# A change to a kernel

A Trainium2 kernel in Tile for eight cores. Each change is traced through the code before it is run; then its result is given, and at the end why.

## The reference

~~~python
import jax, jax.numpy as jnp
from jax import lax
import numpy as np
D_MODEL = 1024
BATCH = 1
SEQ = 512
DEPTH = 2
N_MIXERS = 2
N_A = (DEPTH + 1) // 2
N_B = DEPTH // 2
D_FF = 2816
LRU_WIDTH = D_MODEL
LRU_HEADS = 16
LRU_HEAD_DIM = LRU_WIDTH // LRU_HEADS
LRU_C = 8.0
CONV_WIDTH = 4
SG_WIDTH = D_MODEL
SG_HEADS = 8
SG_HEAD_DIM = SG_WIDTH // SG_HEADS
CHUNK = 128
NORM_EPS = 1e-6
kernel_name = "hybrid_rglru_chunked_gmlp_macaron"
def rms_norm(x, g):
    xf = x.astype(jnp.float32)
    y = xf * lax.rsqrt(jnp.mean(xf * xf, axis=-1, keepdims=True) + NORM_EPS)
    return (y * g.astype(jnp.float32)).astype(x.dtype)
def swiglu(x, w_in, w_out):
    g, u = jnp.split(x @ w_in, 2, axis=-1)
    return (jax.nn.silu(g) * u) @ w_out
def causal_depthwise_conv(x, w, b):
    k_width = w.shape[0]
    s = x.shape[1]
    xp = jnp.pad(x, ((0, 0), (k_width - 1, 0), (0, 0)))
    out = b + xp[:, 0:s] * w[0]
    for k in range(1, k_width):
        out = out + xp[:, k:k + s] * w[k]
    return out
def block_diag_linear(x, w, b):
    bsz, s, _ = x.shape
    h, dh, _ = w.shape
    xh = x.reshape(bsz, s, h, dh)
    return (jnp.einsum('bshi,hij->bshj', xh, w) + b).reshape(bsz, s, h * dh)
def rg_lru(x, w_a, b_a, w_x, b_x, lam):
    f32 = jnp.float32
    xf = x.astype(f32)
    gate_a = jax.nn.sigmoid(block_diag_linear(xf, w_a.astype(f32), b_a.astype(f32)))
    gate_x = jax.nn.sigmoid(block_diag_linear(xf, w_x.astype(f32), b_x.astype(f32)))
    log_a = -LRU_C * gate_a * jax.nn.softplus(-lam.astype(f32))
    a = jnp.exp(log_a)
    mult = jnp.sqrt(-jnp.expm1(2.0 * log_a))
    bx = xf * gate_x * mult
    def combine(left, right):
        a_l, b_l = left
        a_r, b_r = right
        return a_l * a_r, a_r * b_l + b_r
    _, h = lax.associative_scan(combine, (a, bx), axis=1)
    return h.astype(x.dtype)
def recurrent_mixer(x, w_in, conv_w, conv_b, gate_a_w, gate_a_b, gate_x_w, gate_x_b, lam, w_out):
    y, r = jnp.split(x @ w_in, 2, axis=-1)
    y = jax.nn.gelu(y)
    r = causal_depthwise_conv(r, conv_w, conv_b)
    h = rg_lru(r, gate_a_w, gate_a_b, gate_x_w, gate_x_b, lam)
    return (y * h) @ w_out
def spatial_gating_mixer(x, w_in, v_norm, w_s, b_s, w_out):
    bsz, s, _ = x.shape
    u, v = jnp.split(jax.nn.gelu(x @ w_in), 2, axis=-1)
    v = rms_norm(v, v_norm)
    h, p, _ = w_s.shape
    c = v.shape[-1] // h
    vc = v.reshape(bsz, s // p, p, h, c)
    causal = jnp.tril(jnp.ones((p, p), dtype=bool))
    ws = jnp.where(causal[None], w_s, jnp.zeros_like(w_s))
    sg = jnp.einsum('hpq,bnqhc->bnphc', ws, vc) + b_s.T[:, :, None]
    sg = sg.reshape(bsz, s, h * c)
    return (u * sg) @ w_out
def setup_float32(seed: int = 0) -> dict:
    key = jax.random.key(0)
    ks = jax.random.split(key, 32)
    f32 = jnp.float32
    def nrm(k, shape, fan_in):
        return jax.random.normal(k, shape, f32) * (fan_in ** -0.5)
    def gain(k, shape):
        return 1.0 + 0.05 * jax.random.normal(k, shape, f32)
    def small(k, shape):
        return 0.01 * jax.random.normal(k, shape, f32)
    x = jax.random.normal(ks[0], (BATCH, SEQ, D_MODEL), f32)
    a0 = jax.random.uniform(ks[14], (N_A, LRU_WIDTH), f32, 0.9, 0.999)
    p0 = a0 ** (1.0 / LRU_C)
    rec_lambda = jnp.log(p0) - jnp.log1p(-p0)
    return {
        "x": x,
        "ffn1_norm": gain(ks[1], (DEPTH, D_MODEL)),
        "ffn1_w_in": nrm(ks[2], (DEPTH, D_MODEL, 2 * D_FF), D_MODEL),
        "ffn1_w_out": nrm(ks[3], (DEPTH, D_FF, D_MODEL), D_FF),
        "mix_norm": gain(ks[4], (DEPTH, D_MODEL)),
        "ffn2_norm": gain(ks[5], (DEPTH, D_MODEL)),
        "ffn2_w_in": nrm(ks[6], (DEPTH, D_MODEL, 2 * D_FF), D_MODEL),
        "ffn2_w_out": nrm(ks[7], (DEPTH, D_FF, D_MODEL), D_FF),
        "rec_w_in": nrm(ks[8], (N_A, D_MODEL, 2 * LRU_WIDTH), D_MODEL),
        "rec_conv_w": nrm(ks[9], (N_A, CONV_WIDTH, LRU_WIDTH), CONV_WIDTH),
        "rec_conv_b": small(ks[10], (N_A, LRU_WIDTH)),
        "rec_gate_a_w": nrm(ks[11], (N_A, LRU_HEADS, LRU_HEAD_DIM, LRU_HEAD_DIM), LRU_HEAD_DIM),
        "rec_gate_a_b": small(ks[12], (N_A, LRU_HEADS, LRU_HEAD_DIM)),
        "rec_gate_x_w": nrm(ks[13], (N_A, LRU_HEADS, LRU_HEAD_DIM, LRU_HEAD_DIM), LRU_HEAD_DIM),
        "rec_gate_x_b": small(ks[15], (N_A, LRU_HEADS, LRU_HEAD_DIM)),
        "rec_lambda": rec_lambda,
        "rec_w_out": nrm(ks[16], (N_A, LRU_WIDTH, D_MODEL), LRU_WIDTH),
        "sg_w_in": nrm(ks[17], (N_B, D_MODEL, 2 * SG_WIDTH), D_MODEL),
        "sg_v_norm": gain(ks[18], (N_B, SG_WIDTH)),
        "sg_w_s": nrm(ks[19], (N_B, SG_HEADS, CHUNK, CHUNK), CHUNK),
        "sg_b_s": 1.0 + 0.1 * jax.random.normal(ks[20], (N_B, SG_HEADS, CHUNK), f32),
        "sg_w_out": nrm(ks[21], (N_B, SG_WIDTH, D_MODEL), SG_WIDTH),
        "final_norm": gain(ks[22], (D_MODEL,)),
    }
def reference_float32(x, ffn1_norm, ffn1_w_in, ffn1_w_out, mix_norm, ffn2_norm, ffn2_w_in, ffn2_w_out,
              rec_w_in, rec_conv_w, rec_conv_b, rec_gate_a_w, rec_gate_a_b, rec_gate_x_w, rec_gate_x_b,
              rec_lambda, rec_w_out, sg_w_in, sg_v_norm, sg_w_s, sg_b_s, sg_w_out, final_norm):
    h = x
    for i in range(DEPTH):
        h = h + 0.5 * swiglu(rms_norm(h, ffn1_norm[i]), ffn1_w_in[i], ffn1_w_out[i])
        hn = rms_norm(h, mix_norm[i])
        j = i // N_MIXERS
        if i % N_MIXERS == 0:
            m = recurrent_mixer(hn, rec_w_in[j], rec_conv_w[j], rec_conv_b[j], rec_gate_a_w[j], rec_gate_a_b[j],
                                rec_gate_x_w[j], rec_gate_x_b[j], rec_lambda[j], rec_w_out[j])
        else:
            m = spatial_gating_mixer(hn, sg_w_in[j], sg_v_norm[j], sg_w_s[j], sg_b_s[j], sg_w_out[j])
        h = h + m
        h = h + 0.5 * swiglu(rms_norm(h, ffn2_norm[i]), ffn2_w_in[i], ffn2_w_out[i])
    return rms_norm(h, final_norm)
_drawn_inputs = setup_float32
def setup_float32(seed=0):
    import zlib
    import numpy as np
    out = dict(_drawn_inputs(seed))
    spreads = {}
    factors = {'rec_gate_a_b': 48.25, 'rec_gate_x_b': 32.603, 'sg_v_norm': 3.62}
    for name, (base, spread) in spreads.items():
        noise = np.random.default_rng([zlib.crc32(name.encode()), seed]).standard_normal(out[name].shape)
        drawn = base * np.exp(spread * noise) if base else spread * noise
        out[name] = __import__('jax').numpy.asarray(drawn.astype(out[name].dtype))
    for name, factor in factors.items():
        out[name] = (out[name] * factor).astype(out[name].dtype)
    return out
def setup_inputs():
    return {k: jnp.asarray(v).astype(jnp.bfloat16) for k, v in setup_float32(0).items()}
def reference(**inputs):
    out = reference_float32(**{k: v.astype(jnp.float32) for k, v in inputs.items()})
    return jax.tree.map(lambda v: v.astype(jnp.bfloat16), out)
~~~

## The kernel

This version passes the check below. Parts that the changes do not touch are left out, as marked.

~~~python
import heapq
from concourse import mybir
import concourse.bass as bass
from concourse.masks import make_identity
BF = mybir.dt.bfloat16
F32 = mybir.dt.float32
I32 = mybir.dt.int32
ALU = mybir.AluOpType
ACTF = mybir.ActivationFunctionType
AX = mybir.AxisListType
NCH = 4
T = 128
D = 1024
KT = 8
FF = 352
EPS = 1e-6
NS = 6
MAGIC = 1597063007.0
NA, NB, NK = 0.9411765, 0.4705882, 1.00173
NQ = (NK * NB) ** 0.5
RA, RB, RC = -3.1477206393832047, 4.454175598622117, 0.4335691566076589
GROUP = [list(range(8))]
ALL = ("core_a", "core_b", "hbm")
def input_shard_spec():
    return {
        "ffn1_w_out": (None, ALL, None),
        "ffn2_w_out": (None, ALL, None),
        "rec_conv_w": (None, None, ALL),
        "rec_conv_b": (None, ALL),
        "rec_gate_a_w": (None, ALL, None, None),
        "rec_gate_a_b": (None, ALL, None),
        "rec_gate_x_w": (None, ALL, None, None),
        "rec_gate_x_b": (None, ALL, None),
        "rec_lambda": (None, ALL),
        "rec_w_out": (None, ALL, None),
        "sg_v_norm": (None, ALL),
        "sg_w_s": (None, ALL, None, None),
        "sg_b_s": (None, ALL, None),
        "sg_w_out": (None, ALL, None),
    }
class Buf:
    def __init__(self, pool, tag, shape, dt, bufs):
        self.pool, self.tag, self.shape, self.dt, self.bufs = pool, tag, shape, dt, bufs
        self.t = None
    def __getitem__(self, k):
        return self.t[k]
class Corners:
    def __init__(self, bank):
        self.bank, self.free = bank, [0, 1, 2]
    def tile(self, shape, dt, **_):
        i = self.free.pop(0)
        ap = self.bank[0:shape[0], i]
        return Corner((ap if dt == F32 else ap.bitcast(dt))[:, 0:shape[1]], i)
    def give(self, t):
        self.free.append(t.i)
class Corner:
    def __init__(self, ap, i):
        self.ap, self.i = ap, i
    def __getitem__(self, k):
        return self.ap[k]
class Op:
    __slots__ = ("eng", "dur", "fn", "deps", "lat", "c", "bonus", "bufs", "end", "n", "succ", "ready", "idx", "tail", "prio", "late")
class Plan:
    AFTER = {"PE": 0.2, "ACT": 0.145, "DVE": 0.13, "POOL": 0.1, "SP": 0.0}
    ENGINES = ("PE", "ACT", "DVE", "POOL", "SP")
    TICK = 3.413
    def __init__(self, fill):
        self.ops = []
        self.fill = fill
    def op(self, eng, dur, fn, deps=(), bufs=(), lat=0.0, c=0, bonus=0.0):
        o = Op()
        o.eng, o.dur, o.fn, o.lat = eng, dur, fn, lat
        o.deps = [d for d in deps if d is not None]
        o.bufs = list(bufs)
        o.c, o.bonus = c, bonus
        o.succ = []
        o.idx = len(self.ops)
        o.late = lat > 1 and dur < 0.2 and eng == "POOL"
        for d in o.deps:
            d.succ.append(o)
        self.ops.append(o)
        return o
    def _delay(self, a, b):
        if a.eng == "PE" == b.eng:
            return 0.0
        return self.AFTER[a.eng] + a.lat
    def play(self, step, noise, emit):
# ... lines 88 to 106 left out
        while done < len(ops):
# ... lines 108 to 116 left out
            for e in self.ENGINES:
# ... lines 118 to 150 left out
                for b in o.bufs:
                    if id(b) not in taken:
                        taken.add(id(b))
                        slots[b.tag] = slots.get(b.tag, 0) + 1
                        if emit:
                            b.t = b.pool.tile(b.shape, b.dt, name=b.tag, tag=b.tag, bufs=b.bufs)
# ... lines 157 to 177 left out
    def run(self):
        tries = [(step, noise) for step in (4.0, 5.0, 6.0) for noise in range(8)]
        best = min(tries, key=lambda t: self.play(*t, False))
        return self.play(*best, True)
def kernel(tc, ins, outs):
    nc = tc.nc
    out = outs[0]
    pid = nc.sync.partition_id()
    pid_act = nc.scalar.partition_id()
    with (
        tc.sbuf_pool(name="wt", bufs=1) as wp,
        tc.sbuf_pool(name="wk", bufs=1) as wk,
        tc.psum_pool(name="ps", bufs=1) as pp,
        tc.manual_schedule(),
    ):
        build(tc, nc, ins, out, pid, pid_act, wp, wk, pp)
def build(tc, nc, ins, out, pid, pid_act, wp, wk, pp):
    act_, dve, pe, pool, sp = nc.scalar, nc.vector, nc.tensor, nc.gpsimd, nc.sync
    x0 = wp.tile([128, D], BF, name="x0")
    hn0 = wp.tile([128, KT, T], BF, name="hn0")
    n1 = wp.tile([16, 128], BF, name="n1")
    prA = wp.tile([24, 128], BF, name="prA")
    prB = wp.tile([24, 128], BF, name="prB")
    xown = wp.tile([64, D], BF, name="xown")
    warm = wp.tile([128, 512], BF, name="warm")
    dummy = wp.tile([128, 1], F32, name="dummy")
    dve.memset(warm[:], 0.0)
    dve.memset(dummy[:], 0.0)
    for hh in range(2):
        sp.dma_start(out=x0[:, hh * 512:(hh + 1) * 512], in_=ins["x"][0, 0:T, hh * 512:(hh + 1) * 512])
    act_.activation(dummy[:], dummy[:], ACTF.Silu)
    act_.dma_start(out=n1[:], in_=ins["ffn1_norm"].rearrange("l (k p) -> (l k) p", p=128))
    xr = ins["x"][0].rearrange("(c s) d -> c s d", c=NCH)
    act_.dma_start(out=xown[:], in_=xr[:, bass.ds(pid_act * 16, 16), :])
    win, wout, mwin, mwout = {}, {}, {}, {}
    for key in ("f10", "f20", "f11", "f21"):
        win[key] = wp.tile([128, KT, 2, 384], BF, name=f"wi_{key}")
        wout[key] = wp.tile([128, 3, D], BF, name=f"wo_{key}")
    for key in ("rec", "sg"):
        mwin[key] = wp.tile([128, KT, 2, 128], BF, name=f"mwi_{key}")
        mwout[key] = wp.tile([128, D], BF, name=f"mwo_{key}")
    ident = wp.tile([128, 128], BF, name="ident")
    make_identity(nc, ident[:])
    for key in ("f10", "f20", "f11", "f21"):
        dve.memset(win[key][:, :, :, FF:384], 0.0)
    paced = []
    def load(out, in_, pace=True):
        d = sp.dma_start(out=out, in_=in_)
        if pace:
            if len(paced) >= 2:
                tc.add_manual_dep(d.ins, paced[-2].ins.name, mybir.DependencyInfo(
                    mybir.DependencyClass.Sync, mybir.DependencyReason.DATA), reason="pace")
            paced.append(d)
    def load_in(key, wi, l, gu, hh, pace=True):
        src = wi[l].rearrange("(k p) f -> p k f", p=128)
        load(win[key][:, hh * 4:(hh + 1) * 4, gu, 0:FF],
             src[:, hh * 4:(hh + 1) * 4, bass.ds(pid * FF + gu * 2816, FF)], pace)
    def load_out(key, wo, l, pace=True):
        load(wout[key][:, 0:2, :], wo[l, 0:256, :].rearrange("(k p) d -> p k d", p=128), pace)
        load(wout[key][0:96, 2, :], wo[l, 256:352, :], pace)
    def load_mix(key, wi, wo):
        src = wi[0].rearrange("(k p) f -> p k f", p=128)
        for gu in range(2):
            load(mwin[key][:, :, gu, :], src[:, :, bass.ds(pid * 128 + gu * 1024, 128)])
        load(mwout[key][:], wo[0])
    def load_ffn(key, wi, wo, l, pace=True):
        for gu in range(2):
            for hh in range(2):
                load_in(key, wi, l, gu, hh, pace)
        load_out(key, wo, l, pace)
    w1i, w1o, w2i, w2o = ins["ffn1_w_in"], ins["ffn1_w_out"], ins["ffn2_w_in"], ins["ffn2_w_out"]
    load_ffn("f10", w1i, w1o, 0, False)
    load_mix("rec", ins["rec_w_in"], ins["rec_w_out"])
    load(prB[0:16, :], ins["ffn2_norm"].rearrange("l (k p) -> (l k) p", p=128))
    load(prB[16:24, :], ins["final_norm"].rearrange("(k p) -> k p", p=128))
    load_ffn("f20", w2i, w2o, 0)
    load_ffn("f11", w1i, w1o, 1)
    load_mix("sg", ins["sg_w_in"], ins["sg_w_out"])
    wsraw = wp.tile([128, 128], BF, name="wsraw")
    bs = wp.tile([1, 128], BF, name="bs")
    gv = wp.tile([128, 128], BF, name="gv")
    load(wsraw[:], ins["sg_w_s"][0, 0])
    load(bs[:], ins["sg_b_s"][0])
    load(gv[:], ins["sg_v_norm"][0:1, :].broadcast_to([128, 128]))
    load_ffn("f21", w2i, w2o, 1)
    ones = wp.tile([128, 128], BF, name="ones")
    dve.memset(ones[:], 1.0 / D)
    epst = wp.tile([128, 16], BF, name="epst")
    dve.memset(epst[:], 0.0)
    hi = 1.02519989013671875e-3
    dve.memset(epst[0:1, :], hi)
    dve.memset(epst[32:33, :], EPS * D - hi)
    gw = wp.tile([128, 256], BF, name="gw")
    dve.memset(gw[:], 0.0)
    one1 = wp.tile([1, 128], BF, name="one1")
    dve.memset(one1[:], 1.0)
    rbuf = wp.tile([128, 3 + NCH * T], BF, name="rbuf")
    dve.memset(rbuf[:, 0:3], 0.0)
    hscan = [wp.tile([128, T], F32, name=f"hs{c}") for c in range(NCH)]
    hown = [wp.tile([128, KT, 16], F32, name=f"h{c}") for c in range(NCH)]
    n1t = wp.tile([128, 16], F32, name="n1t")
    pta = wp.tile([128, 24], F32, name="pta")
    ptb = wp.tile([128, 24], F32, name="ptb")
    sp2 = wp.tile([128, 1], F32, name="sp2")
    sp2b = wp.tile([128, 1], F32, name="sp2b")
    sqb = wp.tile([128, 1], F32, name="sqb")
    dve.memset(sqb[:], -0.5 * NQ)
    rsd = [[wp.tile([128, 8, 16], F32, name=f"rsd{i}_{c}") for c in range(NCH)] for i in range(2)]
    hb = wp.tile([128, 2], F32, name="hb")
    gvh = wp.tile([128, 128], F32, name="gvh")
    wsm = wp.tile([128, 128], BF, name="wsm")
    wsT = wp.tile([128, 128], BF, name="wsT")
    cdiag = wp.tile([128, 4, 128], BF, name="cdiag")
    adst = [[wp.tile([128, 8, 128], BF, name=f"ad{s}_{c}") for c in range(NCH)] for s in range(2)]
    gdst = [[wp.tile([128, 8, 128], BF, name=f"gd{s}_{c}") for c in range(NCH)] for s in range(2)]
    odst = [gdst[(NS - 1) % 2][c][:].rearrange("p r f -> p (r f)") for c in range(NCH)]
    sdst = [wp.tile([128, 9], F32, name=f"sd_{c}") for c in range(NCH)]
    for c in range(NCH):
        dve.memset(sdst[c][:, 8:9], EPS)
    def ad(s, c):
        return adst[s % 2][c]
    def gd(s, c):
        return gdst[s % 2][c]
    shared = [t[:] for ts in adst + gdst + rsd for t in ts] + [t[:, 0:8] for t in sdst]
    with tc.collective(replica_groups=GROUP, shared_outs=shared, sems=2 * NS * NCH + 4 * NCH) as cc:
        sems = list(cc.sems)
        NROW = {"ffn1_norm": (n1t, 0), "ffn2_norm": (ptb, 0), "final_norm": (ptb, 16)}
        rows = (
            ("lam", ins["rec_lambda"][:, :]),
            ("conv_w", ins["rec_conv_w"][0]),
            ("conv_b", ins["rec_conv_b"][:, :]),
            ("ba", ins["rec_gate_a_b"].rearrange("o h d -> o (h d)")),
            ("bx", ins["rec_gate_x_b"].rearrange("o h d -> o (h d)")),
            ("mix_norm", ins["mix_norm"].rearrange("l (k p) -> (l k) p", p=128)),
        )
        row = 0
        gwr = wp.tile([128, 2, 64], BF, name="gwr")
        prA_loads = []
        bank = pp.tile([128, 4, 128], F32, name="bank")
        junk_ps = bank[:, 3]
        corners = Corners(bank)
        def fill():
            for _ in range(4):
                pe.matmul(junk_ps, warm[:, 0:128], warm[:, 0:128], start=True, stop=True)
        P = Plan(fill)
        def B(tag, shape, dt=F32, bufs=2):
            return Buf(wk, tag, shape, dt, bufs)
        def PB(tag, shape, dt=F32, bufs=2):
            return Buf(pp, tag, shape, dt, bufs)
        def col(nm, i=0):
            t, r = NROW[nm]
            return t[:, r + i:r + i + 1]
        def cols8(nm, l=0):
            t, r = NROW[nm]
            return t[:, r + 8 * l:r + 8 * l + 8]
        def send(src_ap, dst_ap, **kw):
            sem = sems.pop()
            inc = cc.remote_dma_broadcast_einops(dst_ap, src_ap, remote_sem=sem, **kw)
            cc.wait_inc(sem, inc, acquire=[dst_ap])
        def rsqrt(v, dep, p, n, c, bonus, vbufs):
            cost = 0.065 + n / 960.0
            y = B("rsy0" + str(n), [p, n], I32, 3)
            o = P.op("DVE", cost, lambda: dve.tensor_scalar(y[:], v().bitcast(I32), -0.5, MAGIC, ALU.mult, ALU.add),
                     [dep], [y] + vbufs, c=c, bonus=bonus)
# ... lines 342 to 344 left out
            o = P.op("DVE", cost, lambda: dve.tensor_tensor(t[:], yap(), yap(), ALU.mult), [o], [t, y], **kw)
            o = P.op("DVE", cost, lambda: dve.tensor_tensor(z[:], t[:], v(), ALU.mult), [o], [t, z] + vbufs, **kw)
            o = P.op("DVE", cost, lambda: dve.scalar_tensor_tensor(w[:], z[:], RA, z[:], ALU.add, ALU.mult), [o], [z, w], **kw)
            o = P.op("DVE", cost, lambda: dve.scalar_tensor_tensor(r[:], w[:], RB, yap(), ALU.add, ALU.mult), [o], [w, r, y], **kw)
# ... lines 349 to 362 left out
        ops_n1 = P.op("DVE", 0.1, lambda: dve.tensor_scalar(n1t[:], np1[:], RC, None, ALU.mult), [o], [np1], bonus=900)
        def load_op(t):
            return P.op("SP", 0.0, lambda: None, [], lat=t, bonus=1000)
# ... lines 366 to 368 left out
        bn = 50
# ... lines 370 to 372 left out
        o = P.op("DVE", 0.07, lambda: dve.scalar_tensor_tensor(v[:], ss[:, 0:1], EPS, ss[:, 1:2], ALU.add, ALU.add), osq, [ss, v], bonus=bn)
        rs, o = rsqrt(lambda: v[:], o, 128, 1, 0, bn, [v])
        o = P.op("DVE", 0.2, lambda: dve.tensor_scalar(dg[:], ident[:], rs[:], None, ALU.mult), [o], [dg, rs], bonus=bn)
        hn_ready = []
        for half in range(2):
            xp = PB("y", [128, 4, 128], F32, 3)
            def mm(xp=xp, half=half):
                for k in range(4):
                    kk = half * 4 + k
                    pe.matmul(xp[:, k, :], x0[:, kk * 128:(kk + 1) * 128], dg[:], start=True, stop=True)
            om = P.op("PE", 0.3, mm, [o], [xp, dg], bonus=bn)
            if half == 0:
                oe = P.op("DVE", 0.6, lambda xp=xp: dve.tensor_tensor(
                    hn0[:, 0:4, :], xp[:], n1t[:, 0:4].unsqueeze(2).broadcast_to([128, 4, 128]), ALU.mult),
                    [om, ops_n1], [xp], bonus=bn)
            else:
                def ev(xp=xp):
                    for k in range(4):
                        act_.activation(hn0[:, 4 + k, :], xp[:, k, :], ACTF.Copy, scale=n1t[:, 4 + k:5 + k])
# ... lines 392 to 395 left out
        def xot():
            for k in range(KT):
                pe.transpose(xo[:, k, :], xown[:, k * 128:(k + 1) * 128], ident[0:64, 0:64])
        o = P.op("PE", 0.5, xot, [ld], [xo], bonus=30)
        res_ready = [
            P.op("DVE", 0.2, lambda c=c: dve.tensor_copy(hown[c][:], xo[:, :, c * 16:(c + 1) * 16]), [o], [xo], bonus=30, c=(c - 1) % 4)
            for c in range(NCH)
        ]
        def params(raw, dst, n, lo, ng, deps):
            def cp():
                dve.tensor_scalar(dst[:, lo:lo + ng], prp[:, lo:lo + ng], RC, None, ALU.mult)
                if lo:
                    dve.tensor_copy(dst[:, 0:lo], prp[:, 0:lo])
            prp = Buf(corners, "m", [128, 24], BF, 3)
            o = P.op("PE", 0.1, lambda: pe.transpose(prp[:, 0:n], raw[0:n, :], ident[0:n, 0:n]), deps, [prp], bonus=10)
            return P.op("DVE", 0.2, cp, [o], [prp], bonus=10)
        p_ready = params(prA, pta, row, 8, 16, prA_loads + [load_op(11.5)])
        pB_ready = params(prB, ptb, 24, 0, 24, [load_op(18.0)])
        def rec_params():
            act_.activation(sp2[:], col("lam"), ACTF.Softplus, scale=-1.0)
            act_.activation(dummy[:], dummy[:], ACTF.Silu)
        osp = P.op("ACT", 2.8, rec_params, [p_ready])
        def rec_params2():
            dve.tensor_scalar(sp2b[:], sp2[:], 2.000002, None, ALU.mult)
            dve.tensor_scalar(sp2[:], sp2[:], 2.0, None, ALU.mult)
            dve.tensor_scalar(hb[:, 0:1], col("ba"), 0.5, None, ALU.mult)
            dve.tensor_scalar(hb[:, 1:2], col("bx"), 0.5, None, ALU.mult)
            for i in range(2):
                for h in range(2):
                    dve.tensor_copy(gw[h * 64:(h + 1) * 64, i * 128 + h * 64:i * 128 + (h + 1) * 64],
                                    gwr[h * 64:(h + 1) * 64, i, :])
            for j in range(4):
                dve.tensor_scalar(cdiag[:, j, :], ident[:], col("conv_w", j), None, ALU.mult)
        rec_ready = P.op("DVE", 1.5, rec_params2, [osp, load_op(13.5)] + gw_loads)
        ld = load_op(50.0)
        o = P.op("POOL", 0.4, lambda: pool.affine_select(
            out=wsm[:], in_=wsraw[:], pattern=[[-1, 128]], compare_op=ALU.is_ge, fill=0.0, base=0, channel_multiplier=1), [ld])
        wsp = Buf(corners, "m", [128, 128], BF, 3)
        o = P.op("PE", 0.1, lambda: pe.transpose(wsp[:], wsm[:], ident[:]), [o], [wsp])
        def sgp():
            dve.tensor_copy(wsT[:], wsp[:])
            dve.tensor_scalar(gvh[:], gv[:], 0.5 * RC, None, ALU.mult)
        sg_ready = P.op("DVE", 0.4, sgp, [o], [wsp])
        def rhs(s, c, k):
            if s == 0 and c == 0:
                return hn0[:, k, :]
            return gd(s - 1, c)[:].rearrange("p r (k t) -> p k r t", k=KT)[:, k]
        def out_proj(s, c, dep, a, acts, w, nk, scale, odeps=[]):
            ysend = B("ysend", [128, 8, 128], BF, 3)
            evs = []
            for half in range(2):
                y = PB("y", [128, 4, 128], F32, 3)
                def mm(half=half, y=y):
                    for m in range(4):
                        mo = (half * 4 + m) * 128
                        for k in range(nk):
                            r = 96 if k == 2 else 128
                            lhsT = w[0:r, k, mo:mo + 128] if nk > 1 else w[:, mo:mo + 128]
                            pe.matmul(y[:, m, :], lhsT, acts(k)[0:r], start=(k == 0), stop=(k == nk - 1))
                o = P.op("PE", 4 * nk * 0.067, mm, [dep] + odeps, [y, a], c=c)
                def ev(half=half, y=y):
                    yv = ysend[:].rearrange("p s (m t) -> p m s t", m=KT)
                    act_.activation(yv[:, half * 4:(half + 1) * 4], y[:].rearrange("p m (s t) -> p m s t", s=8),
                                    ACTF.Copy, scale=scale)
                evs.append(P.op("ACT", 0.48, ev, [o], [y, ysend], c=c, bonus=2))
            return P.op("POOL", 0.1, lambda: send(ysend[:], ad(s, c)[:], rearrange="R p S f -> S p R f"),
                        evs, [ysend], lat=1.5, c=c, bonus=20)
        def in_proj(s, c, deps, w, gu, m, ps, sl):
            def mm():
                for k in range(KT):
                    pe.matmul(sl(ps), w[:, k, gu, m * 128:(m + 1) * 128], rhs(s, c, k), start=(k == 0), stop=(k == KT - 1))
            return P.op("PE", KT * 0.067, mm, deps, [ps], c=c)
        def ffn(s, c, key, scale, deps, udeps=[], odeps=[]):
            w = win[key]
            g = PB("g", [128, 3, 128])
            u = PB("u", [128, 3, 128])
            og = [in_proj(s, c, deps, w, 0, m, g, lambda ps, m=m: ps[:, m, :]) for m in range(3)]
            ou = [in_proj(s, c, deps + og + udeps, w, 1, m, u, lambda ps, m=m: ps[:, m, :]) for m in range(3)]
            sg = B("sgt", [128, 3, 128], F32, 2)
            a = B("act", [128, 3, 128], BF, 2)
            o = P.op("ACT", 0.4, lambda: act_.activation(sg[:], g[:], ACTF.Silu), og, [g, sg], c=c)
            o = P.op("DVE", 0.47, lambda: dve.tensor_tensor(a[:], sg[:], u[:], ALU.mult), [o] + ou, [sg, u, a], c=c, bonus=2)
            return out_proj(s, c, o, a, lambda k: a[:, k, :], wout[key], 3, scale, odeps)
        def scaled(ps, i, s, c, deps, nm, later):
            x = B(nm + "x", [128, T])
            rs = rsd[s // 3][c][:].rearrange("p r t -> p (r t)")
            if not later:
                return x, P.op("DVE", 0.2, lambda: dve.tensor_tensor(x[:], ps[:, i, :], rs, ALU.mult), deps, [ps, x], c=c)
            raw = B(nm + "raw", [128, T])
            o = P.op("ACT", 0.16, lambda: act_.activation(raw[:], ps[:, i, :], ACTF.Copy), deps[:1], [ps, raw], c=c)
            return x, P.op("POOL", 0.41, lambda: pool.tensor_tensor(x[:], raw[:], rs, ALU.mult), [o] + deps[1:], [raw, x], c=c)
        def gelu2(x, dep, nm, odt, c):
            x2, z2, th = (B(nm + q, [128, T]) for q in ("x2", "z2", "th"))
            g2 = B(nm + "g2", [128, T], odt)
            o = P.op("ACT", 0.2, lambda: act_.activation(x2[:], x[:], ACTF.Square), [dep], [x, x2], c=c)
            o = P.op("DVE", 0.2, lambda: dve.scalar_tensor_tensor(z2[:], x2[:], 1.0 / 0.044715, x[:], ALU.add, ALU.mult), [o], [x2, z2, x], c=c)
            o = P.op("ACT", 0.2, lambda: act_.activation(th[:], z2[:], ACTF.Tanh, scale=0.7978845608028654 * 0.044715), [o], [z2, th], c=c)
            o = P.op("DVE", 0.2, lambda: dve.scalar_tensor_tensor(g2[:], th[:], 1.0, x[:], ALU.add, ALU.mult), [o], [th, x, g2], c=c)
            return g2, o
        def gelu2_pool(x, dep, nm, c):
            x2, z, z2, th, th1, g2 = (B(nm + q, [128, T]) for q in ("x2", "z", "z2", "th", "th1", "g2"))
            o = P.op("ACT", 0.2, lambda: act_.activation(x2[:], x[:], ACTF.Square), [dep], [x, x2], c=c)
            o = P.op("ACT", 0.2, lambda: act_.activation(z[:], x2[:], ACTF.Copy, scale=0.044715, bias=1.0), [o], [x2, z], c=c)
            o = P.op("POOL", 0.41, lambda: pool.tensor_tensor(z2[:], z[:], x[:], ALU.mult), [o], [z, z2, x], c=c)
            o = P.op("ACT", 0.2, lambda: act_.activation(th[:], z2[:], ACTF.Tanh, scale=0.7978845608028654), [o], [z2, th], c=c)
            o = P.op("POOL", 0.27, lambda: pool.tensor_scalar(th1[:], th[:], 1.0, 1.0, ALU.mult, ALU.add), [o], [th, th1], c=c)
            o = P.op("POOL", 0.41, lambda: pool.tensor_tensor(g2[:], th1[:], x[:], ALU.mult), [o], [th1, x, g2], c=c)
            return g2, o
        scan_dep = [None]
        conv_dep = [None]
        def rec(s, c, deps, ors):
            w = mwin["rec"]
            ps = PB("g", [128, 2, 128])
            opr = in_proj(s, c, deps, w, 1, 0, ps, lambda p: p[:, 1, :])
            opy = in_proj(s, c, deps + [opr], w, 0, 0, ps, lambda p: p[:, 0, :])
            off = 3 + c * T
            rs = rsd[0][c][:].rearrange("p r t -> p (r t)")
            o = P.op("DVE", 0.2, lambda: dve.tensor_tensor(rbuf[:, off:off + T], ps[:, 1, :], rs, ALU.mult), [opr, ors], [ps], c=c, bonus=2)
# ... lines 514 to 516 left out
            def conv():
                for j in range(4):
                    b = off - 3 + j
                    pe.matmul(gp[:, 2, :], cdiag[:, j, :], rbuf[:, b:b + T], start=(j == 0), stop=(j == 3))
            o = P.op("PE", 0.27, conv, [o, prev, rec_ready], [gp], c=c, bonus=5)
            rcb = B("rcb", [128, T], BF)
            orc = P.op("ACT", 0.25, lambda: act_.activation(rcb[:], gp[:, 2, :], ACTF.Identity, bias=col("conv_b")), [o], [gp, rcb], c=c)
            def gates():
                for i in range(2):
                    pe.matmul(gp[:, i, :], gw[:, i * 128:(i + 1) * 128], rcb[:], start=True, stop=True)
            ogt = P.op("PE", 0.14, gates, [orc], [gp, rcb], c=c, bonus=5)
            ta, tx, tp, sq, ys, y1, e1, nr, av, tx1, m1, m2, w1, bx = (B(q, [128, T]) for q in (
                "ta", "tx", "tp", "nsq", "nys", "ny1", "ne1", "nr", "av", "tx1", "m1", "m2", "w1", "bx"))
            kw = dict(c=c, bonus=2)
            o = P.op("ACT", 0.25, lambda: act_.activation(ta[:], gp[:, 0, :], ACTF.Tanh, bias=hb[:, 0:1], scale=0.5), [ogt], [gp, ta], **kw)
            otp = P.op("ACT", 0.3, lambda: act_.activation(tp[:], ta[:], ACTF.Tanh, bias=sp2b[:], scale=sp2[:]), [o], [ta, tp], **kw)
            otx = P.op("ACT", 0.25, lambda: act_.activation(tx[:], gp[:, 1, :], ACTF.Tanh, bias=hb[:, 1:2], scale=0.5), [ogt], [gp, tx], c=c)
            o = P.op("POOL", 0.27, lambda: pool.tensor_scalar(tx1[:], tx[:], 1.0, 1.0, ALU.mult, ALU.add), [otx], [tx, tx1], c=c)
            om1 = P.op("POOL", 0.41, lambda: pool.tensor_tensor(m1[:], tx1[:], rcb[:], ALU.mult), [o], [tx1, m1, rcb], c=c)
            osq = P.op("ACT", 0.3, lambda: act_.activation(sq[:], tp[:], ACTF.Square, bias=sqb[:], scale=NQ), [otp], [tp, sq], **kw)
            oys = P.op("ACT", 0.2, lambda: act_.activation(ys[:], tp[:], ACTF.Copy, bias=NA, scale=-NB), [otp], [tp, ys], **kw)
            o = P.op("DVE", 0.2, lambda: dve.scalar_tensor_tensor(y1[:], sq[:], NK * (2.0 - NA - 0.25 * NB), ys[:], ALU.add, ALU.mult), [osq, oys], [sq, ys, y1], **kw)
            o = P.op("DVE", 0.2, lambda: dve.scalar_tensor_tensor(e1[:], tp[:], 1.0, y1[:], ALU.add, ALU.mult), [o], [tp, y1, e1], **kw)
            onr = P.op("DVE", 0.2, lambda: dve.scalar_tensor_tensor(nr[:], e1[:], -2.0, y1[:], ALU.add, ALU.mult), [o], [e1, y1, nr], **kw)
            oav = P.op("ACT", 0.2, lambda: act_.activation(av[:], nr[:], ACTF.Copy, bias=-1.0, scale=-2.0), [onr], [nr, av], **kw)
            om2 = P.op("POOL", 0.41, lambda: pool.tensor_tensor(m2[:], m1[:], tp[:], ALU.mult), [otp, om1], [tp, m1, m2], **kw)
            o1 = P.op("DVE", 0.2, lambda: dve.scalar_tensor_tensor(w1[:], m2[:], -RC, nr[:], ALU.mult, ALU.mult), [onr, om2], [nr, m2, w1], **kw)
            y, oy = rsqrt(lambda: tp[:], otp, 128, T, c, 2, [tp])
            o = P.op("DVE", 0.2, lambda: dve.tensor_tensor(bx[:], w1[:], y[:], ALU.mult), [oy, o1], [y, w1, bx], **kw)
            osc = P.op("DVE", 0.38, lambda: dve.tensor_tensor_scan(
                hscan[c][:], av[:], bx[:], 0.0 if c == 0 else hscan[c - 1][:, T - 1:T], ALU.mult, ALU.add),
                [o, oav, scan_dep[0]], [av, bx], c=c)
            scan_dep[0] = osc
            xy, oxy = scaled(ps, 0, s - 1, c, [opy, ors], "ry", True)
            g2, og = gelu2_pool(xy, oxy, "ry", c)
            a = B("ract", [128, T], BF)
            o = P.op("DVE", 0.2, lambda: dve.scalar_tensor_tensor(a[:], g2[:], 0.5, hscan[c][:], ALU.mult, ALU.mult), [osc, og], [g2, a], c=c)
            return out_proj(s, c, o, a, lambda k: a[:], mwout["rec"], 1, 1.0)
        def sgm(s, c, deps, ors):
            w = mwin["sg"]
            ps = PB("g", [128, 2, 128])
            opv = in_proj(s, c, deps, w, 1, 0, ps, lambda p: p[:, 1, :])
            opu = in_proj(s, c, deps + [opv], w, 0, 0, ps, lambda p: p[:, 0, :])
            xv, oxv = scaled(ps, 1, s - 1, c, [opv, ors], "sv", False)
            vt, ov = gelu2(xv, oxv, "sv", BF, c)
            v2 = PB("u", [128, 128], BF)
            ot = P.op("PE", 0.1, lambda: pe.transpose(v2[:], vt[:], ident[:]), [ov], [vt, v2], c=c, bonus=5)
            junk, st, ms = B("sjunk", [128, T]), B("st", [128, 1]), B("sms", [128, 1])
            o = P.op("ACT", 0.2, lambda: act_.activation(junk[:], v2[:], ACTF.Square, scale=0.5 / 32.0, accum_out=st[:]), [ot], [v2, junk, st], c=c)
            o = P.op("POOL", 0.1, lambda: send(st[:], sdst[c][:, 0:8], repeat="R p f -> S p (R f)"), [o], [st], lat=1.3, c=c, bonus=20)
            xu, oxu = scaled(ps, 0, s - 1, c, [opu, ors], "ry", True)
            u2, ou = gelu2_pool(xu, oxu, "ry", c)
            o = P.op("DVE", 0.1, lambda: dve.tensor_reduce(ms[:], sdst[c][:], AX.X, ALU.add), [o], [ms], c=c)
            rstd, o = rsqrt(lambda: ms[:], o, 128, 1, c, 2, [ms])
            vn = B("svn", [128, T], BF)
            o = P.op("DVE", 0.2, lambda: dve.scalar_tensor_tensor(vn[:], v2[:], rstd[:], gvh[:], ALU.mult, ALU.mult), [o, sg_ready], [v2, rstd, vn], c=c)
            sps = Buf(corners, "m", [128, 128], F32, 3)
            def spat():
                pe.matmul(sps[:], one1[:], bs[:], start=True, stop=False)
                pe.matmul(sps[:], vn[:], wsT[:], start=False, stop=True)
            o = P.op("PE", 0.35, spat, [o], [sps, vn], c=c, bonus=5)
            a = B("ract", [128, T], BF)
            o = P.op("DVE", 0.2, lambda: dve.scalar_tensor_tensor(a[:], u2[:], 0.5, sps[:], ALU.mult, ALU.mult), [o, ou], [u2, sps, a], c=c)
            return out_proj(s, c, o, a, lambda k: a[:], mwout["sg"], 1, 1.0)
        def owner(s, c, gname, gl, dep):
            bn = 8
            d = ad(s, c)
            t1, t2, t3 = B("t1", [128, 4, 128], BF), B("t2", [128, 2, 128], BF), B("t3", [128, 128])
            h = hown[c]
            o = P.op("DVE", 0.335, lambda: dve.tensor_tensor(t1[:], d[:, 0:4], d[:, 4:8], ALU.add), [dep], [t1], c=c, bonus=bn)
            o = P.op("DVE", 0.2, lambda: dve.tensor_tensor(t2[:], t1[:, 0:2], t1[:, 2:4], ALU.add), [o], [t1, t2], c=c, bonus=bn)
            o = P.op("DVE", 0.2, lambda: dve.tensor_tensor(t3[:], t2[:, 0], t2[:, 1], ALU.add), [o], [t2, t3], c=c, bonus=bn)
            hf = h[:].rearrange("p k t -> p (k t)")
            oh = P.op("DVE", 0.2, lambda: dve.tensor_tensor(hf, hf, t3[:], ALU.add), [o, res_ready[c]], [t3], c=c, bonus=bn)
            return norm(s, c, gname, gl, oh)
        def norm(s, c, gname, gl, oh):
            bn = 8
            h = hown[c]
            sq = B("hsq", [128, KT, 16], BF)
            osq = P.op("ACT", 0.2, lambda: act_.activation(sq[:], h[:], ACTF.Square), [oh], [sq], c=c, bonus=bn)
            last = s == NS - 1
            late = s in (0, NS - 2 - 1)
            gready = {"ffn1_norm": ops_n1, "mix_norm": p_ready}.get(gname, pB_ready)
            if late:
                hgb = B("hnsend", [128, KT, 16], BF, 3)
                o = P.op("DVE", 0.2, lambda: dve.tensor_tensor(
                    hgb[:], h[:], cols8(gname, gl).unsqueeze(2).broadcast_to([128, KT, 16]), ALU.mult), [oh, gready], [hgb], c=c, bonus=bn)
                sent = P.op("POOL", 0.1, lambda: send(hgb[:].rearrange("p k t -> p (k t)"), gd(s, c)[:], repeat="R p f -> S p R f"),
                            [o], [hgb], lat=1.5, c=c, bonus=20)
            else:
                hg = B("hgl" if last else "hg", [128, KT, 16], BF if last else F32)
                ohg = P.op("POOL", 0.41, lambda: pool.tensor_tensor(
                    hg[:], h[:], cols8(gname, gl).unsqueeze(2).broadcast_to([128, KT, 16]), ALU.mult), [oh, gready], [hg], c=c, bonus=bn)
            if last:
                return final(c, sq, osq, hg, ohg)
            nps = Buf(corners, "m", [128, 16], F32, 3)
            def nmm():
                pe.matmul(nps[:], ones[:], epst[:], start=True, stop=False)
                for k in range(KT):
                    pe.matmul(nps[:], ones[:], sq[:, k, :], start=False, stop=(k == KT - 1))
            o = P.op("PE", 0.22, nmm, [osq], [nps, sq], c=c, bonus=bn + 10)
            rstd, o = rsqrt(lambda: nps[:], o, 128, 16, c, bn, [nps])
            if late:
                o = P.op("POOL", 0.1, lambda: send(rstd[:], rsd[s // 3][c][:], repeat="R p f -> S p R f"),
                         [o], [rstd], lat=1.2, c=c, bonus=20)
                return sent, o
            hn = B("hnsend", [128, KT, 16], BF, 3)
            o = P.op("DVE", 0.2, lambda: dve.tensor_tensor(
                hn[:], hg[:], rstd[:].unsqueeze(1).broadcast_to([128, KT, 16]), ALU.mult), [o, ohg], [hn, hg, rstd], c=c, bonus=bn)
            return P.op("POOL", 0.1, lambda: send(hn[:].rearrange("p k t -> p (k t)"), gd(s, c)[:], repeat="R p f -> S p R f"),
                        [o], [hn], lat=1.5, c=c, bonus=20)
# ... lines 628 to 630 left out
            def nmm():
                pe.matmul(nps[:], epst[:], ones[:, 0:1], start=True, stop=False)
                for k in range(KT):
                    pe.matmul(nps[:], sq[:, k, :], ones[:, 0:1], start=False, stop=(k == KT - 1))
# ... lines 635 to 637 left out
            def tr():
                for k in range(KT):
                    pe.transpose(op[:, k * 128:(k + 1) * 128], hg[:, k, :], ident[:])
            ot = P.op("PE", 0.55, tr, [ohg], [op, hg], c=c, bonus=bn + 10)
            ob = B("ob", [16, D], BF)
            oa = P.op("DVE", 0.39, lambda: dve.tensor_scalar(ob[:, 0:512], op[:, 0:512], rstd[:], None, ALU.mult), [o, ot], [op, ob, rstd], c=c, bonus=bn)
# ... lines 644 to 664 left out
~~~

## The check

Each version is built for the chip and then run in the instruction-level simulator with its race detector on. The run must end, and the outputs must be finite and agree with the reference within bounds. A version can fail by a data race, a semaphore race, a deadlock, NaN or inf, wrong values, a read of memory that it has not written, or a refusal by the build. The simulator fills memory that was never written with NaN and refuses most reads of bytes that still belong to an earlier tile. Tile gives a tile its slot at its first write; tiles of one tag take their slots in the order in which the code first writes them, while other ready work may be reordered; a deadlock over slots is found when the kernel is built.

## Change 1, to the kernel above

~~~diff
--- before.py
+++ after.py
@@ -20,6 +20,7 @@
 NQ = (NK * NB) ** 0.5
 RA, RB, RC = -3.1477206393832047, 4.454175598622117, 0.4335691566076589
 GROUP = [list(range(8))]
+PE_SUM = [(s, c) for s in (1, 4) for c in range(NCH)] + [(5, 3)]
 ALL = ("core_a", "core_b", "hbm")
 def input_shard_spec():
     return {
@@ -215,7 +216,7 @@
         wout[key] = wp.tile([128, 3, D], BF, name=f"wo_{key}")
     for key in ("rec", "sg"):
         mwin[key] = wp.tile([128, KT, 2, 128], BF, name=f"mwi_{key}")
-        mwout[key] = wp.tile([128, D], BF, name=f"mwo_{key}")
+        mwout[key] = wp.tile([128, 1, D], BF, name=f"mwo_{key}")
     ident = wp.tile([128, 128], BF, name="ident")
     make_identity(nc, ident[:])
     for key in ("f10", "f20", "f11", "f21"):
@@ -239,7 +240,7 @@
         src = wi[0].rearrange("(k p) f -> p k f", p=128)
         for gu in range(2):
             load(mwin[key][:, :, gu, :], src[:, :, bass.ds(pid * 128 + gu * 1024, 128)])
-        load(mwout[key][:], wo[0])
+        load(mwout[key][:, 0, :], wo[0])
     def load_ffn(key, wi, wo, l, pace=True):
         for gu in range(2):
             for hh in range(2):
@@ -288,7 +289,7 @@
     wsm = wp.tile([128, 128], BF, name="wsm")
     wsT = wp.tile([128, 128], BF, name="wsT")
     cdiag = wp.tile([128, 4, 128], BF, name="cdiag")
-    adst = [[wp.tile([128, 8, 128], BF, name=f"ad{s}_{c}") for c in range(NCH)] for s in range(2)]
+    adst = [[wp.tile([128, 2, 8, 64], BF, name=f"ad{s}_{c}") for c in range(NCH)] for s in range(2)]
     gdst = [[wp.tile([128, 8, 128], BF, name=f"gd{s}_{c}") for c in range(NCH)] for s in range(2)]
     odst = [gdst[(NS - 1) % 2][c][:].rearrange("p r f -> p (r f)") for c in range(NCH)]
     sdst = [wp.tile([128, 9], F32, name=f"sd_{c}") for c in range(NCH)]
@@ -299,7 +300,7 @@
     def gd(s, c):
         return gdst[s % 2][c]
     shared = [t[:] for ts in adst + gdst + rsd for t in ts] + [t[:, 0:8] for t in sdst]
-    with tc.collective(replica_groups=GROUP, shared_outs=shared, sems=2 * NS * NCH + 4 * NCH) as cc:
+    with tc.collective(replica_groups=GROUP, shared_outs=shared, sems=3 * NS * NCH + 4 * NCH) as cc:
         sems = list(cc.sems)
         NROW = {"ffn1_norm": (n1t, 0), "ffn2_norm": (ptb, 0), "final_norm": (ptb, 16)}
         rows = (
@@ -440,26 +441,36 @@
             if s == 0 and c == 0:
                 return hn0[:, k, :]
             return gd(s - 1, c)[:].rearrange("p r (k t) -> p k r t", k=KT)[:, k]
-        def out_proj(s, c, dep, a, acts, w, nk, scale, odeps=[]):
-            ysend = B("ysend", [128, 8, 128], BF, 3)
-            evs = []
+        def out_proj(s, c, parts, w, scale, odeps=[]):
+            sent = []
             for half in range(2):
                 y = PB("y", [128, 4, 128], F32, 3)
-                def mm(half=half, y=y):
-                    for m in range(4):
-                        mo = (half * 4 + m) * 128
-                        for k in range(nk):
-                            r = 96 if k == 2 else 128
-                            lhsT = w[0:r, k, mo:mo + 128] if nk > 1 else w[:, mo:mo + 128]
-                            pe.matmul(y[:, m, :], lhsT, acts(k)[0:r], start=(k == 0), stop=(k == nk - 1))
-                o = P.op("PE", 4 * nk * 0.067, mm, [dep] + odeps, [y, a], c=c)
-                def ev(half=half, y=y):
-                    yv = ysend[:].rearrange("p s (m t) -> p m s t", m=KT)
-                    act_.activation(yv[:, half * 4:(half + 1) * 4], y[:].rearrange("p m (s t) -> p m s t", s=8),
-                                    ACTF.Copy, scale=scale)
-                evs.append(P.op("ACT", 0.48, ev, [o], [y, ysend], c=c, bonus=2))
-            return P.op("POOL", 0.1, lambda: send(ysend[:], ad(s, c)[:], rearrange="R p S f -> S p R f"),
-                        evs, [ysend], lat=1.5, c=c, bonus=20)
+                ysend = B("ysend", [128, 8, 64], BF, 6)
+                split = half == 0 and len(parts) > 1
+                groups = [[pt for pt in parts if pt[4] is not parts[-1][4]], [pt for pt in parts if pt[4] is parts[-1][4]]] if split else [parts]
+                steps = [(g, range(4)) for g in groups] if split else [(parts, (0, 1)), (parts, (2, 3))]
+                evs = []
+                o = None
+                for gi, (g, ms) in enumerate(steps):
+                    def mm(g=g, ms=ms, gi=gi, y=y, half=half, split=split):
+                        for x in ([(m, i) for i in range(len(g)) for m in ms] if split else [(m, i) for m in ms for i in range(len(g))]):
+                            m, i = x
+                            a, ap, rows, k, _ = g[i]
+                            mo = (half * 4 + m) * 128
+                            start = (gi == 0 and x == (0, 0)) if split else i == 0
+                            stop = (gi == 1 and x == (3, len(g) - 1)) if split else i == len(g) - 1
+                            pe.matmul(y[:, m, :], w[0:rows, k, mo:mo + 128], ap(), start=start, stop=stop)
+                    o = P.op("PE", len(ms) * len(g) * 0.067, mm, [o] + [pt[4] for pt in g] + odeps, [y] + [pt[0] for pt in g], c=c)
+                    if split and gi == 0:
+                        continue
+                    lo, hi = (0, 4) if split else (ms[0], ms[-1] + 1)
+                    def ev(y=y, ysend=ysend, lo=lo, hi=hi):
+                        yv = ysend[:].rearrange("p s (m t) -> p m s t", m=4)
+                        act_.activation(yv[:, lo:hi], y[:, lo:hi].rearrange("p m (s t) -> p m s t", s=8), ACTF.Copy, scale=scale)
+                    evs.append(P.op("ACT", 0.051 + (hi - lo) * 0.107, ev, [o], [y, ysend], c=c, bonus=2))
+                sent.append(P.op("POOL", 0.1, lambda ysend=ysend, half=half: send(
+                    ysend[:], ad(s, c)[:, half], rearrange="R p S f -> S p R f"), evs, [ysend], lat=1.15 if half else 1.2, c=c, bonus=20))
+            return sent
         def in_proj(s, c, deps, w, gu, m, ps, sl):
             def mm():
                 for k in range(KT):
@@ -467,15 +478,25 @@
             return P.op("PE", KT * 0.067, mm, deps, [ps], c=c)
         def ffn(s, c, key, scale, deps, udeps=[], odeps=[]):
             w = win[key]
-            g = PB("g", [128, 3, 128])
-            u = PB("u", [128, 3, 128])
-            og = [in_proj(s, c, deps, w, 0, m, g, lambda ps, m=m: ps[:, m, :]) for m in range(3)]
-            ou = [in_proj(s, c, deps + og + udeps, w, 1, m, u, lambda ps, m=m: ps[:, m, :]) for m in range(3)]
-            sg = B("sgt", [128, 3, 128], F32, 2)
-            a = B("act", [128, 3, 128], BF, 2)
-            o = P.op("ACT", 0.4, lambda: act_.activation(sg[:], g[:], ACTF.Silu), og, [g, sg], c=c)
-            o = P.op("DVE", 0.47, lambda: dve.tensor_tensor(a[:], sg[:], u[:], ALU.mult), [o] + ou, [sg, u, a], c=c, bonus=2)
-            return out_proj(s, c, o, a, lambda k: a[:, k, :], wout[key], 3, scale, odeps)
+            g, u = PB("g", [128, 3, 128]), PB("u", [128, 3, 128])
+            sg, a = B("sgt", [128, 3, 128], F32, 3), B("act", [128, 3, 128], BF, 3)
+            o = None
+            parts = []
+            for ms in ((0, 1), (2,)):
+                lo, hi = ms[0], ms[-1] + 1
+                for m in ms:
+                    o = in_proj(s, c, deps + [o], w, 0, m, g, lambda ps, m=m: ps[:, m, :])
+                n = 0.0014 * 128 * len(ms)
+                og = P.op("ACT", 0.051 + (hi - lo) * 0.107, lambda lo=lo, hi=hi: act_.activation(sg[:, lo:hi], g[:, lo:hi], ACTF.Silu),
+                          [o], [g, sg], c=c)
+                for m in ms:
+                    o = in_proj(s, c, deps + [o] + udeps, w, 1, m, u, lambda ps, m=m: ps[:, m, :])
+                ou = P.op("DVE", 0.065 + (hi - lo) * 0.135, lambda lo=lo, hi=hi: dve.tensor_tensor(a[:, lo:hi], sg[:, lo:hi], u[:, lo:hi], ALU.mult),
+                          [og, o], [sg, u, a], c=c, bonus=2)
+                for m in ms:
+                    r = 96 if m == 2 else 128
+                    parts.append((a, lambda m=m, r=r: a[0:r, m, :], r, m, ou))
+            return out_proj(s, c, parts, wout[key], scale, odeps)
         def scaled(ps, i, s, c, deps, nm, later):
             x = B(nm + "x", [128, T])
             rs = rsd[s // 3][c][:].rearrange("p r t -> p (r t)")
@@ -551,7 +572,7 @@
             g2, og = gelu2_pool(xy, oxy, "ry", c)
             a = B("ract", [128, T], BF)
             o = P.op("DVE", 0.2, lambda: dve.scalar_tensor_tensor(a[:], g2[:], 0.5, hscan[c][:], ALU.mult, ALU.mult), [osc, og], [g2, a], c=c)
-            return out_proj(s, c, o, a, lambda k: a[:], mwout["rec"], 1, 1.0)
+            return out_proj(s, c, [(a, lambda: a[:], 128, 0, o)], mwout["rec"], 1.0)
         def sgm(s, c, deps, ors):
             w = mwin["sg"]
             ps = PB("g", [128, 2, 128])
@@ -577,17 +598,29 @@
             o = P.op("PE", 0.35, spat, [o], [sps, vn], c=c, bonus=5)
             a = B("ract", [128, T], BF)
             o = P.op("DVE", 0.2, lambda: dve.scalar_tensor_tensor(a[:], u2[:], 0.5, sps[:], ALU.mult, ALU.mult), [o, ou], [u2, sps, a], c=c)
-            return out_proj(s, c, o, a, lambda k: a[:], mwout["sg"], 1, 1.0)
+            return out_proj(s, c, [(a, lambda: a[:], 128, 0, o)], mwout["sg"], 1.0)
         def owner(s, c, gname, gl, dep):
             bn = 8
             d = ad(s, c)
-            t1, t2, t3 = B("t1", [128, 4, 128], BF), B("t2", [128, 2, 128], BF), B("t3", [128, 128])
             h = hown[c]
-            o = P.op("DVE", 0.335, lambda: dve.tensor_tensor(t1[:], d[:, 0:4], d[:, 4:8], ALU.add), [dep], [t1], c=c, bonus=bn)
-            o = P.op("DVE", 0.2, lambda: dve.tensor_tensor(t2[:], t1[:, 0:2], t1[:, 2:4], ALU.add), [o], [t1, t2], c=c, bonus=bn)
-            o = P.op("DVE", 0.2, lambda: dve.tensor_tensor(t3[:], t2[:, 0], t2[:, 1], ALU.add), [o], [t2, t3], c=c, bonus=bn)
             hf = h[:].rearrange("p k t -> p (k t)")
-            oh = P.op("DVE", 0.2, lambda: dve.tensor_tensor(hf, hf, t3[:], ALU.add), [o, res_ready[c]], [t3], c=c, bonus=bn)
+            if (s, c) in PE_SUM:
+                ps = Buf(corners, "m", [128, 128], F32, 3)
+                o = None
+                for half in range(2):
+                    def mm(half=half):
+                        for r in range(8):
+                            pe.matmul(ps[:, half * 64:half * 64 + 64], ident[:], d[:, half, r], start=(r == 0), stop=(r == 7))
+                    o = P.op("PE", 0.3, mm, [dep[half], o], [ps], c=c, bonus=bn + 10)
+                oh = P.op("DVE", 0.2, lambda: dve.tensor_tensor(hf, hf, ps[:], ALU.add), [o, res_ready[c]], [ps], c=c, bonus=bn)
+            else:
+                t1, t2, t3 = B("t1", [128, 4, 2, 64], BF), B("t2", [128, 2, 128], BF), B("t3", [128, 128])
+                o1 = [P.op("DVE", 0.2, lambda half=half: dve.tensor_tensor(t1[:, :, half], d[:, half, 0:4], d[:, half, 4:8], ALU.add),
+                           [dep[half]], [t1], c=c, bonus=bn) for half in range(2)]
+                t1f = lambda a, b: t1[:, a:b].rearrange("p r h f -> p r (h f)")
+                o = P.op("DVE", 0.2, lambda: dve.tensor_tensor(t2[:], t1f(0, 2), t1f(2, 4), ALU.add), o1, [t1, t2], c=c, bonus=bn)
+                o = P.op("DVE", 0.2, lambda: dve.tensor_tensor(t3[:], t2[:, 0], t2[:, 1], ALU.add), [o], [t2, t3], c=c, bonus=bn)
+                oh = P.op("DVE", 0.2, lambda: dve.tensor_tensor(hf, hf, t3[:], ALU.add), [o, res_ready[c]], [t3], c=c, bonus=bn)
             return norm(s, c, gname, gl, oh)
         def norm(s, c, gname, gl, oh):
             bn = 8
~~~

### Trace

1. Hunks in order.
 - `PE_SUM` is new: (1,c), (4,c) and (5,3).
 - `mwout` becomes `[128, 1, D]`, and its load writes `[:, 0, :]`.
 - `adst` becomes `[128, 2, 8, 64]`.
 - `sems` goes from 64 to 88.
 - `out_proj` takes `parts`, returns two sends, and uses `ysend` `[128, 8, 64]` with 6 slots and `y` in two steps.
 - `ffn` works on m = (0,1), then (2); `sgt` and `act` get 3 slots.
 - `rec` and `sgm` pass a one-element `parts`.
 - `owner` sums on PE in a corner of `bank`, or on DVE from halves.

2. `mwout`: the bytes are written by `load(mwout[key][:, 0, :], wo[0])` and read by `w[0:rows, k, mo:mo + 128]` with rows 128 and k 0. Name and bytes agree with 1024 columns. Closed.

3. Does the layout of a half survive the trip? The sender's view is `"p s (m t) -> p m s t", m=4`, so column m·16+t of receiver s holds token t of block half·4+m. The destination `ad(s, c)[:, half]` is [128, 8, 64] and is indexed by sender R. The residual `hf` is `p (k t)`, with k = half·4+m at half·64+m·16+t. PE writes `ps[:, half * 64:half * 64 + 64]`. The DVE path writes `t1[:, :, half]`, and `(h f)` flattens to half·64+f. All match; the slices are [128,4,64] on both sides of the first add, then [128,2,128].

4. Are there enough semaphores? `out_proj` runs for 6 steps and 4 chunks: 24 sends before, 48 now. The remaining sends fitted in 64 − 24 = 40 before, part of `final` being left out. 48 + 40 = 88 = 3·24 + 16. Each send pops its own semaphore, so the two halves never share a count. The chip has 256 per core. Closed.

5. The split half of `out_proj`, for ffn. `parts` holds m = 0, 1 with the first `ou` and m = 2 with the second, so `groups` is two parts, then one. The first step runs i = 0 over m = 0..3, then i = 1. Only x = (0,0) has `start`. Question: do m = 1, 2, 3 then add onto an old tile's values? `y` is 4·128·4 = 2048 bytes, exactly one bank, and the output covers 128 partitions. The Trainium skill's PSUM page states that a first matmul clears the bits of the whole 2 KiB bank over the quadrants written, and that a matmul without the flag overwrites where the bit is clear. So m = 1..3 overwrite at i = 0 and add at i = 1. The second step has `gi == 1`, no start, and adds k = 2 to each m. `stop` is set once, at (3, 0); that page gives it no effect.

6. Can anything clear that bank's bits between the two steps? `fill` writes `junk_ps = bank[:, 3]` with start, but `bank` is another tile, and two live tiles share no bank. The g and u matmuls for m = 2 are in other banks too. PSUM tags g 2, u 2, y 3 and `bank` 1 make 8 banks, unchanged. Closed.

7. The unsplit half: steps (0,1) and (2,3). For each m the parts run consecutively, with start at i == 0 and stop at the last. The clear at m = 2 leaves the data of m = 0, 1, which are finished. ACT may read `y[:, 0:2]` while PE writes `y[:, 2]` in one bank: a collision unless ordered. Both touch one tile, and Tile serializes any same-bank pair of two engines within a tensor.

8. The same question for `ffn`: PE order is g0, g1, u0, u1, g2, u2, chained through `o`. ACT reads `g[:, 0:2]` before or after g2, and DVE reads `u[:, 0:2]` around u2; same-tile bank tracking orders both. The start of g2 clears only bits of completed groups. `sg[:, 2]` and `a[:, 2]` are written by the second trip before the third part is read; `a[0:r, m, :]` with r = 96 matches `wout[...][0:96, 2, :]`.

9. Late binding: `mm` binds g, ms, gi, y, half, split; `ev` binds y, ysend, lo, hi; the part lambdas bind m and r. In `owner`, `half=half` is bound and `ps` is assigned once per call. `ou` is stored per part. Closed.

10. PE sum in a corner: for each half, `ident` times `d[:, half, r]`, bf16 by bf16 into fp32, r = 0 start to r = 7 stop, all inside one op. Question: can `fill` or another corner's start break it, since all share one bank? Such matmuls come between ops, as `mm` issues its eight together. Between halves only bits are cleared; the first half's data stay. The closing add takes `hf` from SBUF and `ps` from PSUM, one PSUM input, which is legal on VectorE.

11. Who orders PE's new read of `d` after arrival? `send` calls `wait_inc(sem, inc, acquire=[dst_ap])` for that half, and `mm` depends on `dep[half]`. For reuse, ad(s+2) is the same tile. A peer sends it only after in-projections from `gd(s + 1)`, gathered from this core after its owner(s+1). That updates `hown` after owner(s), whose add follows both PE reads. Closed through `hf, hf`.

12. Slots. A `y` held between split steps waits for the second `ou`, which needs only g, u, sgt and act already taken. A corner held between sum halves waits for the second send, which needs `y` and `ysend`, neither of which waits for a corner in the printed projection code. No cycle appears. Some of the op lists `[y] + [pt[0] for pt in g]` name `a` two or three times; `if id(b) not in taken` covers the taking, while the release is in left-out `play` lines and cannot be judged.

13. Space: `ysend` stays 6 KiB; `sgt` grows by 1.5 KiB and `act` by 0.75 KiB. Growth is small, and the left-out tags prevent a total.

14. No printed line gives a fault. The riskiest access is the start-once accumulation over four regions of `y`, closed by the bank-wide clear and the 2048-byte tile. What remains is the unseen release of repeated buffers and any check on open groups. The forecast is a pass.

Verdict before the run: it passes the check (chance of passing: 82 in 100).

### Result

The version passed the check.

## Why change 1 passed

A near version gave wrong values:

~~~text
AssertionError: relative error 3.815453e-01 > 2e-2
assert 0.38154532364236826 < 0.02
~~~

From that version to this one:

~~~diff
--- before.py
+++ after.py
@@ -453,5 +453,5 @@
                 o = None
                 for gi, (g, ms) in enumerate(steps):
-                    def mm(g=g, ms=ms, gi=gi, y=y, half=half):
+                    def mm(g=g, ms=ms, gi=gi, y=y, half=half, split=split):
                         for x in ([(m, i) for i in range(len(g)) for m in ms] if split else [(m, i) for m in ms for i in range(len(g))]):
                             m, i = x
~~~

The riskiest place is the split half of `out_proj`, where one sum in `y` spans two ops. The code decides its outcome: `Buf` has `t = None` until `play` assigns it, so `mm` must run after `out_proj` has returned. Any name it does not bind then holds its last loop value. After half 1, `split` is False.

This version binds `split=split`. The first half-0 step in `ffn` then puts `start` on x = (0, 0) only, and the second step, `gi == 1`, adds the third part. The Trainium skill's PSUM page gives the hardware rule: a start clears the bits of the whole 2 KiB bank, and a later matmul overwrites where the bit is clear and adds where it is set.

The near version binds the other five names but not `split`. Its half-0 steps therefore take `else i == 0`. In the second step the group has one part, so each of the four m starts afresh and overwrites the sum of the first two parts. Half 0 of each `ffn` output keeps only 96 of its 352 rows of contraction. The values stay finite and nothing races, which fits `relative error 3.815453e-01`; the message names no line. `rec` and `sgm` have one part, so their `split` is False either way.

The trace in hindsight. Step 9 decided it: "`mm` binds g, ms, gi, y, half, split" is the binding that the near version lacks. It closed this in a line, without saying that the loop leaves `split` False or what that would cost. Step 5 supplied the other part, the single start and the additions after it.



Steps 4, 12 and 13 leaned partly on left-out lines. The pass settles, for this check, the 88 semaphores, the release of an `a` listed more than once, the space, and the handling of open groups. How the chip behaves was not run.

To carry over. When matmul flags are computed inside a closure that a planner runs later, check that every loop variable it reads, the mode flag included, is bound at definition. Then work out the start flags with the value the loop leaves behind.
